# A change to a kernel

A Trainium2 kernel in Tile. Each change is traced through the code before it is run; then its result is given, and at the end why.

## The inputs

From the reference program:

~~~python
D_MODEL = 1024
BATCH = 1
SEQ = 2048
DEPTH = 1
MIX_WIDTH = D_MODEL
GLA_WIDTH = MIX_WIDTH // 2
GLA_HEADS = 4
GLA_DV = GLA_WIDTH // GLA_HEADS
GLA_DK = GLA_DV // 2
GLA_KEY_WIDTH = GLA_HEADS * GLA_DK
GATE_RANK = 16
GATE_TAU = 16.0
CHUNK = 64
FNET_WIDTH = MIX_WIDTH - GLA_WIDTH
FNET_GROUPS = 4
FNET_GDIM = FNET_WIDTH // FNET_GROUPS
LN_EPS = 1e-5
RMS_EPS = 1e-6
DEEPNORM_ALPHA = (2.0 * DEPTH) ** 0.25
DEEPNORM_BETA = (8.0 * DEPTH) ** -0.25
_SPLITS = [GLA_KEY_WIDTH,
           GLA_KEY_WIDTH,
           GLA_WIDTH,
           GATE_RANK,
           GATE_RANK,
           GLA_WIDTH,
           FNET_WIDTH,
           FNET_WIDTH]
IN_WIDTH = sum(_SPLITS)
_OFFSETS = list(np.cumsum(_SPLITS)[:-1])
kernel_name = "hybrid_gla_fnet_deepnorm_encoder"
_drawn_inputs = setup_inputs
def setup_inputs(seed: int = 0) -> dict:
    key = jax.random.key(seed)
    ks = jax.random.split(key, 12)
    x = jax.random.normal(ks[0], (BATCH, SEQ, D_MODEL), jnp.float32)
    w_in = jax.random.normal(ks[1], (DEPTH, D_MODEL, IN_WIDTH), jnp.float32) * D_MODEL ** -0.5
    v0, v1 = 2 * GLA_KEY_WIDTH, 2 * GLA_KEY_WIDTH + GLA_WIDTH
    w_in = w_in.at[:, :, v0:v1].multiply(DEEPNORM_BETA)
    w_gate_up_fwd = jax.random.normal(ks[2], (DEPTH, GATE_RANK, GLA_KEY_WIDTH), jnp.float32) * GATE_RANK ** -0.5
    b_gate_fwd = jax.random.normal(ks[3], (DEPTH, GLA_KEY_WIDTH), jnp.float32) * 0.1
    w_gate_up_bwd = jax.random.normal(ks[4], (DEPTH, GATE_RANK, GLA_KEY_WIDTH), jnp.float32) * GATE_RANK ** -0.5
    b_gate_bwd = jax.random.normal(ks[5], (DEPTH, GLA_KEY_WIDTH), jnp.float32) * 0.1
    gla_norm_g = 1.0 + 0.02 * jax.random.normal(ks[6], (DEPTH, GLA_WIDTH), jnp.float32)
    w_fnet = jax.random.normal(ks[7], (DEPTH, FNET_GROUPS, FNET_GDIM, FNET_GDIM), jnp.float32) * FNET_GDIM ** -0.5
    w_out = jax.random.normal(ks[8], (DEPTH, MIX_WIDTH, D_MODEL), jnp.float32) * (MIX_WIDTH ** -0.5 * DEEPNORM_BETA)
    ln_g = 1.0 + 0.02 * jax.random.normal(ks[9], (DEPTH, D_MODEL), jnp.float32)
    ln_b = 0.02 * jax.random.normal(ks[10], (DEPTH, D_MODEL), jnp.float32)
    return {"x": x, "w_in": w_in, "w_gate_up_fwd": w_gate_up_fwd, "b_gate_fwd": b_gate_fwd,
            "w_gate_up_bwd": w_gate_up_bwd, "b_gate_bwd": b_gate_bwd, "gla_norm_g": gla_norm_g,
            "w_fnet": w_fnet, "w_out": w_out, "ln_g": ln_g, "ln_b": ln_b}
def setup_inputs(seed=0):
    import zlib
    import numpy as np
    out = dict(_drawn_inputs(seed))
    spreads = {}
    factors = {'w_gate_up_fwd': 4.062,
     'b_gate_fwd': 8.0,
     'w_gate_up_bwd': 3.977,
     'b_gate_bwd': 8.0,
     'gla_norm_g': 8.0,
     'ln_g': 2.85,
     'ln_b': 2.921}
    for name, (base, spread) in spreads.items():
        noise = np.random.default_rng([zlib.crc32(name.encode()), seed]).standard_normal(out[name].shape)
        drawn = base * np.exp(spread * noise) if base else spread * noise
        out[name] = __import__('jax').numpy.asarray(drawn.astype(out[name].dtype))
    for name, factor in factors.items():
        out[name] = (out[name] * factor).astype(out[name].dtype)
    return out
~~~

## The kernel

This version passes the check below. Parts that the changes do not touch are left out, as marked.

~~~python
import math
from contextlib import ExitStack
import numpy as np
import concourse.bass as bass
import concourse.tile as tile
from concourse import mybir
F32 = mybir.dt.float32
F32R = mybir.dt.float32r
BF16 = mybir.dt.bfloat16
U8 = mybir.dt.uint8
I32 = mybir.dt.int32
AF = mybir.ActivationFunctionType
ALU = mybir.AluOpType
PSUM = bass.MemoryType.PSUM
DRAM = bass.MemoryType.DRAM
P = 128
SEQ = 2048
DM = 1024
KB = DM // P
BLK = 256
NBLK = SEQ // BLK
NCH = SEQ // P
H = 4
TAU = 16.0
ALPHA = 2.0 ** 0.25
LN_EPS = 1e-5
RMS_EPS64 = 64e-6
MID = 63
WARM = 11
LIMIT = 28.0
NS = 6
LAST = ((0, 1), (0, 2), (0, 6), (0, 5), (0, 3), (1, 1), (1, 6), (0, 7), (1, 7), (0, 4), (1, 4), (1, 5), (1, 3), (1, 2))
CAP = (LIMIT + 1.0) * TAU
def f32(ap):
    return ap.bitcast(F32)
class Kern:
    def __init__(self, tc, ctx, a):
        self.tc, self.nc, self.ctx, self.a = tc, tc.nc, ctx, a
    def pool(self, name, bufs=1, space=None, ctx=None):
        kw = {} if space is None else {"space": space}
        return (ctx or self.ctx).enter_context(self.tc.tile_pool(name=name, bufs=bufs, **kw))
    def split(self, hi, lo, src, lo_eng=None, hi_eng=None):
        nc = self.nc
        if hi_eng is None:
            nc.scalar.copy(out=hi, in_=src)
        else:
            hi_eng.tensor_copy(out=hi, in_=src)
        return (lo_eng or nc.vector).tensor_tensor(out=lo, in0=src, in1=f32(hi), op=ALU.subtract)
    def load_w(self, tag, src, nkb, cols, eng=None):
        nc = self.nc
        w = self.wpool.tile([P, 2, nkb, cols], F32R, name=tag + "_w", tag=tag)
        for k in range(nkb):
            for c in range(0, cols, 512):
                cs = slice(c, c + 512)
                raw = self.xpool.tile([P, 512], F32, name="wraw", tag="wraw", bufs=4)
                nc.sync.dma_start(out=raw, in_=src[:, k, cs])
                self.split(w[:, 0, k, cs], w[:, 1, k, cs], raw, eng, eng)
        return w
    def load_x(self, b, lo_eng=None):
        nc = self.nc
        halves = []
        for hf in range(2):
            raw = self.xpool.tile([P, 4, BLK], F32, name="xraw", tag="xraw", bufs=2)
            self.x_dma = nc.sync.dma_start(out=raw, in_=self.a["xt"][b, :, 4 * hf:4 * hf + 4, :])
            t = self.xpool.tile([P, 2, 4, BLK], F32R, name="xhl", tag="xhl", bufs=4)
            self.x_lo = self.split(t[:, 0], t[:, 1], raw, lo_eng)
            halves.append(t)
        return halves
    def proj_t(self, ps, xh, w, c0):
        for k in range(KB):
            x = xh[k // 4]
            for i, (s, m) in enumerate(((0, 0), (0, 1), (1, 0))):
                mm = self.nc.tensor.matmul(ps, w[:, s, k, c0:c0 + P], x[:, m, k % 4, :],
                                           start=(k == 0 and i == 0), stop=(k == KB - 1 and i == 2))
        return mm
    def proj_n(self, ps, xh, w, t, c0, cols, ks=range(KB)):
        for k in ks:
            x = xh[k // 4]
            for i, (s, m) in enumerate(((0, 0), (0, 1), (1, 0))):
                self.nc.tensor.matmul(ps, x[:, s, k % 4, t * P:(t + 1) * P], w[:, m, k, c0:c0 + cols],
                                      start=(k == 0 and i == 0), stop=(k == KB - 1 and i == 2))
    def ps(self, tag, shape, bufs):
        return self.psum.tile(shape, F32, name=tag, tag=tag, bufs=bufs)
    def mm(self, shape):
        return self.ps("mm", shape, 4)
    def pa(self, shape):
        return self.ps("pa", shape, 2)
    def pg(self, shape):
        return self.ps("pg", shape, 2)
    def run(self):
# ... lines 91 to 95 left out
        self.u_d = d.tile([P, NCH, 512], F32, name="u_d")
        self.zf_d = [d.tile([P, 4, BLK], F32, name=f"zf_d{b}") for b in range(NBLK)]
        self.zg_d = [d.tile([P, 4, BLK], F32, name=f"zg_d{b}") for b in range(NBLK)]
        self.mf_d = d.tile([P, 4, SEQ], F32, name="mf_d")
        self.q_d = [d.tile([P, 4, BLK], F32, name=f"q_d{b}") for b in range(NBLK)]
        self.qr_d = [d.tile([P, 2, BLK], F32, name=f"qr_d{b}") for b in range(NBLK)]
        self.kr_d = [d.tile([P, 2, BLK], F32, name=f"kr_d{b}") for b in range(NBLK)]
        self.oi_d = [d.tile([P, 2, 512], F32, name=f"oi_d{b}") for b in range(NBLK)]
# ... lines 104 to 112 left out
    def open_main(self, ctx):
        self.mctx = ctx
        self.wpool = self.pool("wts", ctx=ctx)
        self.xpool = self.pool("xs", ctx=ctx)
    def phase1(self):
        nc, a = self.nc, self.a
        V, G = nc.vector, nc.gpsimd
        ADD, SUB = ALU.add, ALU.subtract
        with ExitStack() as ctx:
            wt = {}
            big = [self.wpool.tile([P, 4, 2, 4, BLK], F32R, name=t + "_s", tag=t) for t in ("wC", "wB")]
# ... lines 124 to 126 left out
            for j, c in enumerate((1, 2)):
                wt[1, c] = [self.fpool.tile([P, 4, BLK], F32R, name="w4", tag=f"h{2 * j + i}") for i in range(2)]
            src = (a["w_u"], a["w_zf"])
            def w_split(u, c, raw):
                self.split(wt[u, c][0], wt[u, c][1], raw)
            ts = [[self.fpool.tile([P, 2, BLK], F32, name="ws", tag=f"t{2 - 2 * u + h}") for h in range(2)]
                  + [self.xpool.tile([P, 2, BLK], F32, name="ws", tag="wraw", bufs=4) for h in range(2)] for u in range(2)]
            def w_half(u, c, o):
                for h in range(2):
                    ks = slice(2 * h, 2 * h + 2)
                    self.split(wt[u, c][0][:, ks], wt[u, c][1][:, ks], ts[u][2 * o + h])
            def w_prep(rp):
                RW = {}
                def load(u, qs):
                    for q in qs:
                        RW[u, q] = rp.tile([P, 4, BLK], F32, name="raww", tag="raww", bufs=6)
                        nc.sync.dma_start(out=RW[u, q], in_=src[u][:, q // 2 * 4:q // 2 * 4 + 4, q % 2 * BLK:(q % 2 + 1) * BLK])
                load(0, (0, 2, 1, 3))
                load(1, (0, 2))
                for u in range(2):
                    T = ts[u]
                    r = lambda q, h: RW[u, q][:, 2 * h:2 * h + 2]
                    def sub(o, x, y):
                        V.tensor_tensor(out=o, in0=x, in1=y, op=SUB)
# ... lines 151 to 170 left out
            def w_late():
                t = self.wpool.tile([P, 4, 2, 4, BLK], F32R, name="wA_s", tag="wA")
                for j, c in enumerate(((0, 7), (1, 7), (0, 4), (1, 4))):
                    wt[c] = [t[:, j, i] for i in range(2)]
                for c, o in ((7, 0), (4, 1)):
                    for u in (1, 0):
                        w_half(u, c, o)
            self.gn = self.const.tile([P, 4], F32, name="gn")
            def zg_first(rp):
                w = self.wzg = self.wpool.tile([P, 2, KB, 512], F32R, name="wA_w", tag="wA")
                xh = [[self.xpool.tile([P, 2, 4, BLK], F32R, name="xhl", tag="xhl", bufs=4) for _ in range(2)] for _ in range(2)]
                ps = {}
                def load(dst, src, hi, lo):
                    nc.sync.dma_start(out=dst, in_=src)
                    self.split(hi, lo, dst)
                def raw():
                    return rp.tile([P, 4, BLK], F32, name="raww", tag="raww", bufs=6)
                def mms(bs, cs, ks):
                    for k in ks:
                        for b in bs:
                            for c in cs:
                                if k == 0:
                                    ps[b, c] = self.pa([P, BLK]) if b and c > 1 else self.mm([P, BLK])
                                for i, (s, m) in enumerate(((0, 0), (0, 1), (1, 0))):
                                    nc.tensor.matmul(ps[b, c], w[:, s, k, c * P:(c + 1) * P], xh[b][k // 4][:, m, k % 4],
                                                     start=(k == 0 and i == 0), stop=(k == KB - 1 and i == 2))
                for hf in range(2):
                    xr = self.xpool.tile([P, 4, BLK], F32, name="xraw", tag="xraw", bufs=2)
# ... lines 199 to 221 left out
            def zg_out(b, c, ps, zp, n=1):
                zs = zp.tile([P, 2, BLK], F32, name="zs", tag=f"t{c}")
                nc.scalar.activation(out=zs[:, 0:n], in_=ps, func=AF.Silu)
                nc.scalar.activation(out=zs[:, 0:n], in_=zs[:, 0:n], func=AF.Copy, scale=self.gn[:, c:c + 1])
                for i in range(n):
                    nc.sync.dma_start(out=self.zg_d[b + i][:, c], in_=zs[:, i])
            steps = [(pr, q) for pr in range(1, NBLK // 2) for q in range(4)]
            xq = {}
            def load_q(i):
                if i >= len(steps):
                    return
                pr, q = steps[i]
                raw = self.xpool.tile([P, 2, 2, BLK], F32, name="xraw", tag="xraw", bufs=2)
                for b in range(2):
                    nc.sync.dma_start(out=raw[:, :, b], in_=a["xt"][2 * pr + b, :, 2 * q:2 * q + 2, :])
                t = self.xpool.tile([P, 2, 2, 2, BLK], F32R, name="xhl", tag="xhl", bufs=4)
                self.split(t[:, 0], t[:, 1], raw)
                xq[i] = t
# ... lines 240 to 271 left out
            def slot(dt=F32R):
                i = cnt[0] % NS
                cnt[0] += 1
                return (self.xpool if i < 4 else st).tile([P, 2, 4, BLK], dt, name="x", tag="xhl" if i < 4 else "xh2",
                                                          bufs=4 if i < 4 else NS - 4)
            def quad_x(p, q):
                return a["xt"][2 * p + q // 2][:, q % 2 * 4:q % 2 * 4 + 4]
            def x_raw(p, q, load=True):
                i = cnt[1] % 4
                cnt[1] += 1
                t = (self.xpool if i < 2 else st).tile([P, 4, BLK], F32, name="xraw", tag="xraw", bufs=2)
                if load:
                    nc.sync.dma_start(out=t, in_=quad_x(p, q))
                return t
            def x_split(x, c, raw):
                if c not in x:
                    x[c] = slot()
                self.split(x[c][:, 0], x[c][:, 1], raw)
            def x_sum(o, i, j, op=SUB):
                V.tensor_tensor(out=o, in0=i, in1=j, op=op)
# ... lines 292 to 305 left out
            def x_prep(p, x):
                a11 = x_raw(p, 0)
                x_split(x, 1, a11)
                yield
                a12 = x_raw(p, 1)
                x_split(x, 2, a12)
                yield
                yield from x_rest(x, a11, a12, x_raw(p, 2), x_raw(p, 3))
            ORDER = (6, 5, 3, 7, 4)
            def product(u, c, x):
                ps = self.mm([P, 2, BLK])
                w, xc = wt[u, c], [x[c][:, i] for i in range(2)]
                s_, m_ = (xc, w) if u == 0 else (w, xc)
                for i in range(2):
                    for k in range(4):
                        for j, (s, m) in enumerate(((0, 0), (0, 1), (1, 0))):
                            nc.tensor.matmul(ps[:, i], s_[s][:, k, i * P:(i + 1) * P], m_[m][:, k],
                                             start=(k == 0 and j == 0), stop=(k == 3 and j == 2))
                return ps
            acc = {}
            def tmp(p, u, n):
                acc[p, u, n] = (st if u else self.fpool).tile([P, 2, BLK], F32, name=f"t{u}{n}", tag=f"t{n}")
            def store(u, n, p, i, j):
                t = acc.pop((p, u, n))
                if u:
                    self.last_silu = nc.scalar.activation(out=t, in_=t, func=AF.Silu)
                    nc.sync.dma_start(out=self.zf_d[2 * p + i][:, 2 * j:2 * j + 2], in_=t)
                else:
                    nc.sync.dma_start(out=self.u_d[:, 4 * p + 2 * i:4 * p + 2 * i + 2, j * BLK:(j + 1) * BLK], in_=t)
            def run(u, c, p, x):
                ps = product(u, c, x)
                T = lambda n: acc[p, u, n]
# ... lines 338 to 386 left out
            NP = NBLK // 2
# ... lines 388 to 392 left out
            for p in range(NP):
# ... lines 394 to 399 left out
                for n, (u, c, _) in enumerate(seq):
# ... lines 401 to 405 left out
                    if p == NP - 1 and (u, c) == (1, 4):
                        self.fw = self.wpool.tile([P, 56, P], F32, name="fw", tag="wA")
# ... lines 408 to 412 left out
    def fft_load(self, g):
        u = self.fw[:, 16 * (g % 2):16 * (g % 2) + 16]
        n = 4 if g == 0 else NCH
        for b in range(0, NCH, n):
            self.nc.sync.dma_start(out=u[:, b:b + n], in_=self.u_d[:, b:b + n, g * P:(g + 1) * P])
    def consts(self):
        nc, a = self.nc, self.a
        ident = self.ident = self.const.tile([P, P], F32, name="ident")
        nc.sync.dma_start(out=ident, in_=a["ident"])
        mf = self.mf = self.const.tile([P, P], F32, name="mf")
        nc.sync.dma_start(out=mf, in_=a["maskf"])
        mb = self.mb = self.const.tile([P, 512], U8, name="mb")
# ... lines 425 to 427 left out
        wgr = self.xpool.tile([97, 512], F32, name="wgr", tag="wraw", bufs=4)
        wg = self.wg = self.const.tile([98, 512], F32R, name="wg")
        wgl = self.xpool.tile([97, 512], F32R, name="wgl", tag="wraw", bufs=4)
# ... lines 431 to 435 left out
        wlo_d = self.dram.tile([1, 512], F32, name="wlo_d")
        nc.sync.dma_start(out=wlo_d, in_=f32(wgl[96:97]))
        nc.sync.dma_start(out=f32(wg[97:98]), in_=wlo_d)
    def phase2(self):
        nc, a = self.nc, self.a
        with ExitStack() as ctx:
            fp = self.pool("p2", ctx=ctx)
            yps = [self.pool("p2y" + i, ctx=ctx) for i in "01"]
            cw = self.xpool.tile([P, 768], F32, name="cw", tag="xraw", bufs=2)
# ... lines 445 to 447 left out
            wcs = [[self.fpool.tile([P, 512], F32R, name="wcs", tag=f"t{2 * i + j}") for j in range(2)] for i in range(2)]
# ... lines 449 to 453 left out
            def fft(g, out):
                V = nc.vector
# ... lines 456 to 467 left out
                def stt(out, x, s, y, op=ALU.add):
                    V.scalar_tensor_tensor(out=out, in0=x, scalar=float(s), in1=y, op0=ALU.mult, op1=op)
                def tt(out, x, y, op):
                    V.tensor_tensor(out=out, in0=x, in1=y, op=op)
                ADD, SUB = ALU.add, ALU.subtract
                e, o = eo[:, 0:8], eo[:, 8:16]
                F, D = tm[:, 0:4], tm[:, 4:8]
                tt(F, e[:, 0:4], e[:, 4:8], ADD)
                tt(D, e[:, 0:4], e[:, 4:8], SUB)
                BR = lambda k: bb[:, k]
                BI = lambda k: bb[:, 8 + k]
# ... lines 479 to 490 left out
                A = tm[:, 0:3]
                B = tm[:, 3:6]
# ... lines 493 to 514 left out
                for i, (lo, st) in enumerate(((1, 1), (3, 1), (5, 1), (0, 7))):
                    t = self.fpool.tile([P, 2, 4, P], F32R, name="bhl", tag=f"h{i}")
# ... lines 517 to 526 left out
            et = self.wpool.tile([P, 2, 9, 384], F32R, name="et", tag="wB")
            def et_load(ks):
                for k in ks:
                    raw = self.xpool.tile([P, 384], F32, name="eraw", tag="wraw", bufs=4)
                    nc.sync.dma_start(out=raw, in_=a["etab"][:, k])
                    self.split(et[:, 0, k], et[:, 1, k], raw)
                    yield
            def prelude():
                yield from fft(0, bt0)
                yield from et_load((1, 2, 3, 4, 5))
                yield next(nf1)
                yield from et_load((6, 7, 0, 8))
                yield next(nf1)
                yield next(nf1)
            def qk_block(b, xh):
                for c0, d in ((256, self.kr_d[b]), (0, self.qr_d[b])):
                    ps = self.mm([P, 2, BLK])
                    for i in range(2):
                        self.qk_mm = self.proj_t(ps[:, i], xh, self.wqk, c0 + i * P)
                        if i == 0:
                            yield
                    qe = yps[1].tile([P, 2, BLK], F32, name="qe", tag="qe", bufs=2)
                    self.last_ev = nc.scalar.copy(out=qe, in_=ps)
                    nc.scalar.dma_start(out=d, in_=qe)
                    yield
            def stage2(g, bt, ks):
                yhl = fp.tile([P, 2, 2, 256], F32R, name="yhl", tag="yhl", bufs=2)
# ... lines 554 to 570 left out
            def mixdown(g, ks, yhl, yv):
# ... lines 572 to 588 left out
                qs = fp.tile([P, 2, P], F32, name="qs", tag="qs")
# ... lines 590 to 594 left out
            def gate_f(g, yf):
                for b in range(NBLK):
                    zf = yps[1].tile([P, BLK], F32, name="zfl", tag="zfl", bufs=4)
                    nc.sync.dma_start(out=zf, in_=self.zf_d[b][:, g, :])
                    yb = yf[:, b * BLK:(b + 1) * BLK]
                    (nc.gpsimd if g < 3 else nc.vector).tensor_tensor(out=yb, in0=yb, in1=zf, op=ALU.mult)
                    if b % 2:
                        bs = slice((b - 1) * BLK, (b + 1) * BLK)
                        nc.sync.dma_start(out=self.mf_d[:, g, bs], in_=yf[:, bs])
            def fnet_pe():
# ... lines 605 to 613 left out
                for g in range(4):
                    nb = [] if g else nb1
                    nf = nf1 if g == 0 else fft(g + 1, nb) if g < 3 else iter(())
                    yf = yps[g % 2].tile([P, SEQ], F32, name="yf", tag="yf")
# ... lines 618 to 635 left out
            def qk_all():
                xn = self.x0
                for b in range(NBLK):
                    xh = xn
                    if b + 1 < NBLK:
                        xn = self.load_x(b + 1)
                    yield from qk_block(b, xh)
            ga, gb = qk_all(), fnet_pe()
            def wvg_load():
                w = self.wvg = self.wpool.tile([P, 2, KB, 544], F32R, name="wA_w", tag="wA")
                raws = []
                for k in range(KB + 4):
                    if 0 < k <= KB:
                        raw = self.xpool.tile([P, 512], F32, name="wraw", tag="wraw", bufs=4)
                        nc.sync.dma_start(out=raw, in_=a["w_vg"][:, k - 1, 0:512])
                        raws.append((raw, w[:, 0, k - 1, 0:512], w[:, 1, k - 1, 0:512]))
                    elif k == 0:
                        raw = self.xpool.tile([P, KB, 32], F32, name="wraw", tag="wraw", bufs=4)
# ... lines 654 to 675 left out
    def phase3(self):
        nc, a = self.nc, self.a
        V = nc.vector
        S = self.wpool.tile([P, NCH, 512], F32, name="S", tag="wC")
# ... lines 680 to 682 left out
        cmid = self.const.tile([P, NCH, 4], F32, name="cmid")
        cend = self.const.tile([P, NCH, 4], F32, name="cend")
        cst = self.const.tile([P, NCH, 4], F32, name="cst")
        alpha = self.const.tile([P, NCH, 4], F32, name="alpha")
# ... lines 687 to 692 left out
        with ExitStack() as ctx:
            ga = self.pool("p3a", ctx=ctx)
            gp = self.pool("p3", ctx=ctx)
            rst = ga.tile([P, 2, 512], U8, name="rst")
# ... lines 697 to 700 left out
            one = ga.tile([P, 1], F32, name="one")
            nc.gpsimd.memset(one, 1.0)
            def gate_evac(pg_, t, rn):
                sl = pg_[:, 240:272]
                nc.scalar.copy(out=rn[:, t, 0:32].bitcast(F32R), in_=sl)
                self.rn_ev = nc.scalar.copy(out=rn[:, t, 64:96].bitcast(F32R), in_=sl)
                V.tensor_tensor(out=rn[:, t, 32:64].bitcast(F32R), in0=sl, in1=rn[:, t, 0:32], op=ALU.subtract)
            state = {}
            def pw_part(xh, t, blk, ks=range(KB)):
                if ks[0] == 0:
                    blk["pw"] = self.mm([P, 272])
                pw = blk["pw"]
                self.proj_n(pw, xh, wvg, t, 272, 272, ks)
                if ks[-1] < KB - 1:
                    return
                v = ga.tile([P, 512], F32, name="v", tag="v", bufs=5)
                blk["v"].append(v)
                gate_evac(pw, t, blk["rn"])
                nc.scalar.copy(out=v[:, 272:512], in_=pw[:, 0:240])
            def pv_part(xh, t, blk, pv=None, ks=range(KB)):
                if pv is None:
                    pv = self.mm([P, 272])
                self.proj_n(pv, xh, wvg, t, 0, 272, ks)
                if ks[-1] == KB - 1:
                    nc.scalar.copy(out=blk["v"][t][:, 0:272], in_=pv)
                return pv
            def gate_t(blk):
                rn = blk["rn"]
                tp = self.mm([P, 2, P])
                R = blk["R"] = ga.tile([98, BLK], F32R, name="R", tag="R", bufs=1)
                nc.vector.memset(f32(R[96:98]), 1.0)
                for t in range(2):
                    nc.tensor.transpose(tp[0:96, t], rn[:, t], ident)
                return nc.scalar.copy(out=R[0:96], in_=tp[0:96].rearrange("p t j -> p (t j)"))
            def gates(b, blk):
                R = blk["R"]
                pool = gp if b % 2 else ga
                g = pool.tile([P, 4, BLK], F32, name="g", tag="g")
# ... lines 739 to 750 left out
            def gates1(b, blk):
                pool = gp if b % 2 else ga
                zs, g = blk.pop("z")
                for z, gi in zs:
                    nc.scalar.activation(out=gi, in_=gi, func=AF.Ln, bias=one, scale=1.0)
                    V.scalar_tensor_tensor(out=gi, in0=z, scalar=0.0, in1=gi, op0=ALU.min, op1=ALU.subtract)
                c = pool.tile([P, 4, BLK], F32, name="c", tag="c")
                g2 = g.rearrange("p h t -> p (h t)")
                c2 = c.rearrange("p h t -> p (h t)")
                r2 = rst.rearrange("p t s -> p (t s)")
                V.tensor_tensor_scan(out=c2[0:64], data0=r2[0:64], data1=g2[0:64], initial=0.0,
                                     op0=ALU.mult, op1=ALU.add)
                V.tensor_tensor_scan(out=c2[64:128, ::-1], data0=r2[64:128, ::-1], data1=g2[64:128, ::-1], initial=0.0,
                                     op0=ALU.mult, op1=ALU.add)
                c8 = c.rearrange("p h (t j) -> p (h t) j", j=P)
                g8 = g.rearrange("p h (t j) -> p (h t) j", j=P)
                blk["gc"] = g, c, g8, c8
            def gates2(b, blk):
                g, c, g8, c8 = blk["gc"]
                cv = c.rearrange("p h (t j) -> p t h j", j=P)
                cs_ = slice(2 * b, 2 * b + 2)
                nc.scalar.copy(out=cmid[:, cs_], in_=cv[:, :, :, MID])
                for o, f, r in ((cend, P - 1, 0), (cst, 0, P - 1)):
                    nc.scalar.copy(out=o[0:64, cs_], in_=cv[0:64, :, :, f])
                    nc.scalar.copy(out=o[64:128, cs_], in_=cv[64:128, :, :, r])
                V.tensor_tensor(out=g8, in0=c8, in1=c8[:, :, MID:MID + 1].broadcast_to([P, 8, P]), op=ALU.subtract)
                self.clip_ev = V.tensor_scalar(out=g8, in0=g8, scalar1=-CAP, scalar2=CAP, op0=ALU.max, op1=ALU.min)
            def gates3(b, blk):
                g, c, g8, c8 = blk["gc"]
                eq = c
                nc.scalar.activation(out=eq, in_=g, func=AF.Exp, scale=1.0 / TAU)
                nc.scalar.activation(out=g, in_=g, func=AF.Exp, scale=-1.0 / TAU)
                blk["eq"], blk["ek"] = eq, g
                scaled(blk)
                alphas(b)
                if b < NBLK - 1:
                    nc.sync.dma_start(out=self.q_d[b], in_=blk["q"])
            def qk_load(b, blk):
                blk["q"] = self.px.tile([P, 4, BLK], F32, name="qp", tag="qp", bufs=2)
                blk["kr"] = gp.tile([P, 4, BLK], F32, name="kr", tag="kr")
                for o, d in ((blk["q"], self.qr_d[b]), (blk["kr"], self.kr_d[b])):
                    for dr in range(2):
                        nc.sync.dma_start(out=o[64 * dr:64 * dr + 64].rearrange("d (i p) t -> d i p t", p=2),
                                          in_=d.rearrange("(p d) i t -> d i p t", p=2))
            def scaled(blk):
                V.tensor_tensor(out=blk["q"], in0=blk["q"], in1=blk["eq"], op=ALU.mult)
                self.sc_ev = V.tensor_tensor(out=blk["ek"], in0=blk["kr"], in1=blk["ek"], op=ALU.mult)
                blk["k"] = blk["ek"]
            def gla_a(b, t, blk):
                gla_s(b, t, blk)
                gla_m(blk)
            def gla_s(b, t, blk):
                q, k = blk["q"], blk["k"]
                ts_ = slice(t * P, (t + 1) * P)
                af = self.pa([P, 4, P])
                ab = self.pa([P, 4, P])
                for h in range(4):
                    nc.tensor.matmul(af[:, h], k[0:64, h, ts_], q[0:64, h, ts_], start=True, stop=True)
                    nc.tensor.matmul(ab[:, h], k[64:128, h, ts_], q[64:128, h, ts_], start=True, stop=True)
                kt = self.pg([P, 4, P])
                for h in range(4):
                    nc.tensor.transpose(kt[:, h], k[:, h, ts_], ident)
                ks = gp.tile([P, 4, P], F32, name="ks", tag="ks", bufs=2)
                self.ks_ev = nc.scalar.copy(out=ks, in_=kt)
                blk["sc"] = af, ab, ks
            def gla_m(blk):
                af, ab, ks = blk.pop("sc")
                at = gp.tile([P, 4, P], F32, name="at", tag="at", bufs=2)
                V.tensor_tensor(out=at, in0=af, in1=mf.rearrange("p (o i) -> p o i", o=1).broadcast_to([P, 4, P]), op=ALU.mult)
                self.at_ev = V.copy_predicated(at.rearrange("p h i -> p (h i)"), mb, ab.rearrange("p h i -> p (h i)"))
                blk["ak"].append((at, ks))
            def gla_b(b, t, blk, fuse=False):
                n = 2 * b + t
                (at, ks), v = blk["ak"][t], blk["v"][t]
                if t == 0:
                    blk["oi"] = self.px.tile([P, 2, 512], F32, name="oi", tag="oi", bufs=2)
                up = self.pg([P, 512])
                for h in range(4):
                    nc.tensor.matmul(up[:, h * P:(h + 1) * P], ks[:, h], v[:, h * P:(h + 1) * P], start=True, stop=True)
                if n + 1 < NCH:
                    nc.scalar.copy(out=S[0:64, n + 1], in_=up[0:64])
                if n > 0:
                    nc.scalar.copy(out=S[64:128, n - 1], in_=up[64:128])
                op = self.pg([P, 512])
                for h in range(4):
                    nc.tensor.matmul(op[:, h * P:(h + 1) * P], v[:, h * P:(h + 1) * P], at[:, h], start=not fuse or h == 0, stop=not fuse)
                if fuse:
                    blk["op"] = op
                    return
                self.oi_ev = nc.scalar.copy(out=blk["oi"][:, t], in_=op)
                if t == 1 and b < NBLK - 1:
                    nc.sync.dma_start(out=self.oi_d[b], in_=blk["oi"])
            def alphas(b):
                n0, n1 = 2 * b, 2 * b + 1
                lo = max(n0 - 1, 0)
                for o in (cend, cst):
                    V.tensor_tensor(out=o[:, n0:n0 + 2], in0=o[:, n0:n0 + 2], in1=cmid[:, n0:n0 + 2], op=ALU.subtract)
                tf = gp.tile([P, 2, 4], F32, name="tf", tag="tf", bufs=2)
                m = n1 - lo
                V.tensor_tensor(out=tf[0:64, 0:m], in0=cend[0:64, lo:n1], in1=cmid[0:64, lo + 1:n1 + 1], op=ALU.add)
                V.tensor_tensor(out=tf[64:128, 0:m], in0=cend[64:128, lo + 1:n1 + 1], in1=cmid[64:128, lo:n1], op=ALU.add)
                nc.scalar.activation(out=alpha[0:64, lo:n1], in_=tf[0:64, 0:m], func=AF.Exp, scale=1.0 / TAU)
                nc.scalar.activation(out=alpha[64:128, lo + 1:n1 + 1], in_=tf[64:128, 0:m], func=AF.Exp, scale=1.0 / TAU)
            def after(*evs):
                es = ExitStack()
                for e in evs:
                    es.enter_context(self.tc.issue_after(e.ins))
                return es
            wof = self.wof_load()
            prev, old, xn = None, None, self.load_x(0)
            for b in range(NBLK):
                xh = xn
                blk = {"v": [], "ak": [], "rn": ga.tile([P, 2, 96], F32, name="rn", tag="rn")}
# ... lines 864 to 902 left out
                if b > 1:
                    gla_a(b - 1, 0, prev)
                    with after(self.ks_ev, self.at_ev):
                        gates1(b, blk)
                elif b == 0:
                    gates1(b, blk)
                pv = pv_part(xh, 1, blk, None, range(5))
                if b > 1:
                    gla_b(b - 1, 0, prev)
                pv_part(xh, 1, blk, pv, range(5, KB))
                if b == 1:
                    gla_a(0, 0, prev)
                    with after(self.ks_ev, self.at_ev):
                        gates1(b, blk)
                elif b:
                    gla_s(b - 1, 1, prev)
                    if b < NBLK - 1:
                        gla_m(prev)
                old, prev = prev, blk
            b = NBLK
            h15, h14 = self.head[NCH - 1], self.head[NCH - 2]
            self.outp(h15, [4, 5, 6, 7], (0,))
            with after(self.ks_ev):
                gates2(b - 1, prev)
            with after(self.clip_ev):
                gla_m(old)
            with after(self.ks_ev):
                gates3(b - 1, prev)
            self.outp(h15, [4, 5, 6, 7], (1,))
            gla_b(b - 2, 1, old)
            self.chain_f(2 * b - 3, 2 * b - 1)
            gla_a(b - 1, 0, prev)
            with after(self.sc_ev, self.ks_ev):
                self.wog = self.load_w("wA", a["w_out"][:, 0:4], 4, 1024)
            self.outp(h14, [4, 5, 6, 7], (0,))
            gla_a(b - 1, 1, prev)
            gla_b(b - 1, 0, prev)
            nc.sync.dma_start(out=prev["oi"][:, 1].rearrange("p (h j) -> p h j", h=4), in_=self.zg_d[b - 1][:, :, P:2 * P])
            self.chain_f(2 * b - 1, 2 * b)
            self.find_range(gp)
            gla_b(b - 1, 1, prev, True)
    def find_range(self, gp):
        V, nc = self.nc.vector, self.nc
        fl = gp.tile([P, NCH * 4], F32, name="fl")
        V.scalar_tensor_tensor(out=fl, in0=self.cend.rearrange("p n h -> p (n h)"), scalar=-1.0,
                               in1=self.cst.rearrange("p n h -> p (n h)"), op0=ALU.mult, op1=ALU.max)
        fm = gp.tile([P, 2], F32, name="fm")
        V.tensor_reduce(out=fm[:, 0:1], in_=fl, axis=mybir.AxisListType.X, op=ALU.max)
        V.tensor_scalar(out=fm[:, 1:2], in0=fm[:, 0:1], scalar1=LIMIT * TAU, scalar2=None, op0=ALU.is_gt)
        fs = self.pg([1, 1])
        one = gp.tile([P, 1], F32, name="fone")
        V.memset(one, 1.0)
        nc.tensor.matmul(fs, fm[:, 1:2], one, start=True, stop=True)
        self.flag = self.const.tile([1, 1], I32, name="flag")
        V.tensor_copy(out=self.flag, in_=fs)
    def p4_start(self, last=None):
        a = self.a
        self.blks = {}
        if last:
            self.blks[NBLK - 1] = last
        else:
            for _ in self.wof_load():
                pass
        self.p4_load(NBLK - 1)
        self.head = {n: self.p4_head(n) for n in (NCH - 1, NCH - 2)}
        if not last:
            self.wog = self.load_w("wA", a["w_out"][:, 0:4], 4, 1024)
    def wof_load(self):
        nc = self.nc
        w = self.wof = self.wpool.tile([P, 2, 4, 1024], F32R, name="wB_w", tag="wB")
        for k in range(4):
            raws = []
            for c in (0, 512):
                raw = self.xpool.tile([P, 512], F32, name="wraw", tag="wraw", bufs=4)
# ... lines 977 to 985 left out
    def p4_load(self, b):
        nc = self.nc
        d = self.blks.setdefault(b, {})
        mf = d["mf"] = self.xpool.tile([P, 4, BLK], F32, name="mf4", tag="xraw", bufs=2)
        nc.sync.dma_start(out=mf, in_=self.mf_d[:, :, b * BLK:(b + 1) * BLK])
        if "q" not in d:
            d["q"] = self.px.tile([P, 4, BLK], F32, name="qp4", tag="qp", bufs=2)
            nc.sync.dma_start(out=d["q"], in_=self.q_d[b])
            d["oi"] = self.px.tile([P, 2, 512], F32, name="oi4", tag="oi", bufs=2)
            nc.sync.dma_start(out=d["oi"], in_=self.oi_d[b])
    def general(self):
        reg = self.nc.values_load(self.flag[0:1, 0:1], min_val=0, max_val=P)
        with self.tc.If(reg > 0):
# ... lines 999 to 1002 left out
            with ExitStack() as ctx:
                self.open_main(ctx)
                self.px = self.pool("px0", ctx=ctx)
                self.S = self.wpool.tile([P, NCH, 512], F32, name="S0", tag="wC")
# ... lines 1007 to 1011 left out
    def general_head(self, gp, h):
        nc, a = self.nc, self.a
        V = nc.vector
        wq = gp.tile([P, KB, 2, 64], F32, name="gwq", tag="gwq")
        wk = gp.tile([P, KB, 2, 64], F32, name="gwk", tag="gwk")
        wv = gp.tile([P, KB, P], F32, name="gwv", tag="gwv")
        wl = gp.tile([P, KB, 32], F32, name="gwl", tag="gwl")
        wz = gp.tile([33, P], F32, name="gwz", tag="gwz")
# ... lines 1020 to 1026 left out
        one = gp.tile([P, 1], F32, name="gone", tag="gone")
        V.memset(one, 1.0)
        q, k, v, al = [gp.tile([P, SEQ], F32, name=f"g{c}", tag=f"g{c}") for c in "qkva"]
        lr = gp.tile([33, BLK], F32, name="glr", tag="glr")
        V.memset(lr[32:33], 1.0)
        for b in range(NBLK):
            bs = slice(b * BLK, (b + 1) * BLK)
            x = gp.tile([P, KB, BLK], F32, name="gx", tag="gx", bufs=2)
# ... lines 1035 to 1046 left out
            g = gp.tile([P, BLK], F32, name="gg", tag="gg")
# ... lines 1048 to 1052 left out
        vd = self.dram.tile([P, SEQ], F32, name=f"vd{h}")
        od = self.dram.tile([P, SEQ], F32, name=f"od{h}")
        nc.sync.dma_start(out=vd, in_=v)
        with self.tc.For_i(0, P, 1) as i:
            s = gp.tile([P, SEQ], F32, name="gs", tag="gs")
            st = gp.tile([P, SEQ], F32, name="gst", tag="gst")
            row = gp.tile([1, SEQ], F32, name="grow", tag="grow")
# ... lines 1060 to 1071 left out
        o = gp.tile([P, SEQ], F32, name="go", tag="gs")
# ... lines 1073 to 1075 left out
    def chain_step(self, dst, src, n, dr):
        ds = slice(64 * dr, 64 * dr + 64)
        S = self.S
        E = self.nc.gpsimd
        E.tensor_tensor(out=S[ds, dst], in0=S[ds, dst], in1=S[ds, src], op=ALU.add)
        d3 = S[ds, dst].rearrange("p (h v) -> p h v", h=4)
        al = self.alpha[ds, n].rearrange("p (h o) -> p h o", o=1).broadcast_to([64, 4, P])
        E.tensor_tensor(out=d3, in0=d3, in1=al, op=ALU.mult)
    def chain_f(self, n0, n1):
        for n in range(max(n0 - 1, 0), min(n1 - 1, NCH - 1)):
            if n + 1 < NCH:
                self.chain_step(n + 1, n, n, 0)
    def p4_head(self, n):
        t = n % 2
        mix = self.xpool.tile([P, 2, 8, P], F32R, name="mix", tag="xhl", bufs=4)
        self.split(mix[:, 0, 4:8], mix[:, 1, 4:8], self.blks[n // 2]["mf"][:, :, t * P:(t + 1) * P])
        return {"mix": mix}
    def outp(self, c, ebs, halves=(0, 1), cuts=((0, 512), (512, 512)), get=None):
        nc = self.nc
        w = self.wof if ebs[0] >= 4 else self.wog
        if ebs[0] >= 4:
            c.setdefault("y", []).extend(((get or self.mm)([P, cuts[i][1]]), *cuts[i]) for i in halves)
        for y, lo, m in c["y"][halves[0]:halves[-1] + 1]:
            for eb in ebs:
                for i, (s, v) in enumerate(((0, 0), (0, 1), (1, 0))):
                    nc.tensor.matmul(y, c["mix"][:, s, eb], w[:, v, eb % 4, lo:lo + m],
                                     start=(eb == 4 and i == 0), stop=(eb == 3 and i == 2))
    def phase4(self):
        nc, a = self.nc, self.a
        V = nc.vector
        with ExitStack() as ctx:
            p4 = self.pool("p4", ctx=ctx)
            lng = p4.tile([P, DM], F32, name="lng")
            lnb = p4.tile([P, DM], F32, name="lnb")
            nc.sync.dma_start(out=lng, in_=a["ln_g"].broadcast_to([P, DM]))
            nc.sync.dma_start(out=lnb, in_=a["ln_b"].broadcast_to([P, DM]))
            ones = p4.tile([P, P], F32R, name="ones")
            nc.vector.memset(f32(ones), 1.0 / P)
            e1 = p4.tile([P, 2], F32, name="e1")
            nc.vector.memset(e1[:, 0:1], RMS_EPS64)
            nc.vector.memset(e1[:, 1:2], LN_EPS)
            zgm = {}
            def prep(n):
                b, t = n // 2, n % 2
                ts_ = slice(t * P, (t + 1) * P)
                if t == 1 and b not in self.blks:
                    self.p4_load(b)
                d = self.blks[b]
                fuse = n == NCH - 1 and "op" in d
                if "zg" not in d:
                    d["zg"] = p4.tile([P, 4, BLK], F32, name="zg4", tag="zg4", bufs=1)
# ... lines 1127 to 1129 left out
                xr = p4.tile([P, DM], F32, name="xr", tag="xr", bufs=2)
# ... lines 1131 to 1138 left out
                o = p4.tile([P, 512], F32, name="o4", tag="o4", bufs=2)
                sq = p4.tile([P, 512], F32, name="sq", tag="sq", bufs=2)
# ... lines 1141 to 1144 left out
                for h in range(4):
                    hs = slice(h * P, (h + 1) * P)
                    nc.tensor.matmul(ip[:, hs], self.S[:, n, hs], qp[:, h], start=not fuse, stop=not fuse or h == 3)
                if fuse:
                    nc.scalar.activation(out=sq, in_=ip, func=AF.Square)
                    V.tensor_copy(out=o, in_=ip)
                else:
                    V.tensor_tensor(out=o, in0=ip, in1=oi, op=ALU.add)
                    nc.scalar.activation(out=sq, in_=o, func=AF.Square)
                shl = p4.tile([P, 2, 512], F32R, name="shl", tag="shl", bufs=1)
                self.split(shl[:, 0], shl[:, 1], sq)
                c.update(o=o, zg=zg, xr=xr, sq=sq, shl=shl, n=n)
                return c
            def norm(c):
                ms = self.pg([P, 512])
                nc.tensor.matmul(ms, ones, c["shl"][:, 0], start=True, stop=False)
                nc.tensor.matmul(ms, ones, c["shl"][:, 1], start=False, stop=True)
                rs, o, zg, mix = c["sq"], c["o"], c["zg"], c["mix"]
                nc.scalar.activation(out=rs, in_=ms, func=AF.Ln, bias=e1[:, 0:1], scale=1.0)
                self.rs = nc.scalar.activation(out=rs, in_=rs, func=AF.Exp, scale=-0.5)
                V.tensor_tensor(out=o, in0=o, in1=rs, op=ALU.mult)
                o3 = o.rearrange("p (h j) -> p h j", h=4)
                zgm[c["n"]] = (V if c["n"] >= NCH - 2 else nc.gpsimd).tensor_tensor(out=zg, in0=o3, in1=zg, op=ALU.mult)
                self.split(mix[:, 0, 0:4], mix[:, 1, 0:4], zg)
            def finish(n, c):
                xr = c["xr"]
                r = p4.tile([P, DM], F32, name="r", tag="r", bufs=2)
                st = p4.tile([P, 4, 6], F32, name="st", tag="st", bufs=2)
                w = min(m for _, _, m in c["y"])
                for y, lo, m in c["y"]:
                    hs = slice(lo, lo + m)
                    V.scalar_tensor_tensor(out=r[:, hs], in0=xr[:, hs], scalar=ALPHA, in1=y, op0=ALU.mult, op1=ALU.add)
                    for i in range(lo // w, (lo + m) // w):
                        V.bn_stats(out=st[:, i], in_=r[:, i * w:i * w + w])
                mv = p4.tile([P, 4], F32, name="mv", tag="mv", bufs=2)
                V.bn_aggr(out=mv[:, 0:2], in_=st[:, 0:DM // w])
                nc.scalar.activation(out=mv[:, 2:3], in_=mv[:, 1:2], func=AF.Ln, bias=e1[:, 1:2], scale=1.0)
                nc.scalar.activation(out=mv[:, 2:3], in_=mv[:, 2:3], func=AF.Exp, scale=-0.5)
                V.scalar_tensor_tensor(out=mv[:, 3:4], in0=mv[:, 0:1], scalar=-1.0, in1=mv[:, 2:3], op0=ALU.mult, op1=ALU.mult)
                if n == 0:
                    for hf in range(2):
                        hs = slice(hf * 512, hf * 512 + 512)
                        V.scalar_tensor_tensor(out=r[:, hs], in0=r[:, hs], scalar=mv[:, 0:1], in1=lng[:, hs],
                                               op0=ALU.subtract, op1=ALU.mult)
                        V.scalar_tensor_tensor(out=r[:, hs], in0=r[:, hs], scalar=mv[:, 2:3], in1=lnb[:, hs],
                                               op0=ALU.mult, op1=ALU.add)
                        nc.sync.dma_start(out=a["out"][n * P:(n + 1) * P, hs], in_=r[:, hs])
                    return
                nc.scalar.activation(out=r, in_=r, func=AF.Identity, bias=mv[:, 3:4], scale=mv[:, 2:3])
                V.tensor_tensor(out=r, in0=r, in1=lng, op=ALU.mult)
                nc.gpsimd.tensor_tensor(out=r, in0=r, in1=lnb, op=ALU.add)
                nc.sync.dma_start(out=a["out"][n * P:(n + 1) * P, :], in_=r)
# ... lines 1197 to 1251 left out
def kernel(**inputs):
# ... lines 1253 to 1256 left out
    for name, arr in _layout(inputs).items():
        key = f"in_{name}_dram"
        arrays[key] = arr
        aps[name] = nc.dram_tensor(key, arr.shape, mybir.dt.from_np(arr.dtype), kind="ExternalInput").ap()
    aps["out"] = nc.dram_tensor("out_0_dram", (SEQ, DM), F32, kind="ExternalOutput").ap()
# ... lines 1262 to 1267 left out
~~~

## The check

Each version is built for the chip and then run in the instruction-level simulator with its race detector on. The run must end, and the outputs must be finite and agree with the reference within bounds. A version can fail by a data race, a semaphore race, a deadlock, NaN or inf, wrong values, a read of memory that it has not written, or a refusal by the build. The simulator fills memory that was never written with NaN and refuses most reads of bytes that still belong to an earlier tile. Tile gives a tile its slot at its first write; tiles of one tag take their slots in the order in which the code first writes them, while other ready work may be reordered; a deadlock over slots is found when the kernel is built.

## Change 1, to the kernel above

~~~diff
--- before.py
+++ after.py
@@ -773,16 +773,23 @@
                 for o, f, r in ((cend, P - 1, 0), (cst, 0, P - 1)):
                     nc.scalar.copy(out=o[0:64, cs_], in_=cv[0:64, :, :, f])
                     nc.scalar.copy(out=o[64:128, cs_], in_=cv[64:128, :, :, r])
-                V.tensor_tensor(out=g8, in0=c8, in1=c8[:, :, MID:MID + 1].broadcast_to([P, 8, P]), op=ALU.subtract)
-                self.clip_ev = V.tensor_scalar(out=g8, in0=g8, scalar1=-CAP, scalar2=CAP, op0=ALU.max, op1=ALU.min)
-            def gates3(b, blk):
+                if b < NBLK - 1:
+                    middle(blk)
+            def middle(blk, t=None):
                 g, c, g8, c8 = blk["gc"]
-                eq = c
-                nc.scalar.activation(out=eq, in_=g, func=AF.Exp, scale=1.0 / TAU)
-                nc.scalar.activation(out=g, in_=g, func=AF.Exp, scale=-1.0 / TAU)
-                blk["eq"], blk["ek"] = eq, g
-                scaled(blk)
-                alphas(b)
+                hs = slice(0, 8) if t is None else slice(t, 8, 2)
+                n = 8 if t is None else 4
+                V.tensor_tensor(out=g8[:, hs], in0=c8[:, hs], in1=c8[:, hs, MID:MID + 1].broadcast_to([P, n, P]), op=ALU.subtract)
+                self.clip_ev = V.tensor_scalar(out=g8[:, hs], in0=g8[:, hs], scalar1=-CAP, scalar2=CAP, op0=ALU.max, op1=ALU.min)
+            def gates3(b, blk, t=None):
+                g, c, g8, c8 = blk["gc"]
+                hs = slice(0, 8) if t is None else slice(t, 8, 2)
+                nc.scalar.activation(out=c8[:, hs], in_=g8[:, hs], func=AF.Exp, scale=1.0 / TAU)
+                nc.scalar.activation(out=g8[:, hs], in_=g8[:, hs], func=AF.Exp, scale=-1.0 / TAU)
+                blk["eq"], blk["ek"] = c, g
+                scaled(blk, slice(0, BLK) if t is None else slice(t * P, t * P + P))
+                if t is None:
+                    alphas(b)
                 if b < NBLK - 1:
                     nc.sync.dma_start(out=self.q_d[b], in_=blk["q"])
             def qk_load(b, blk):
@@ -792,9 +799,10 @@
                     for dr in range(2):
                         nc.sync.dma_start(out=o[64 * dr:64 * dr + 64].rearrange("d (i p) t -> d i p t", p=2),
                                           in_=d.rearrange("(p d) i t -> d i p t", p=2))
-            def scaled(blk):
-                V.tensor_tensor(out=blk["q"], in0=blk["q"], in1=blk["eq"], op=ALU.mult)
-                self.sc_ev = V.tensor_tensor(out=blk["ek"], in0=blk["kr"], in1=blk["ek"], op=ALU.mult)
+            def scaled(blk, ts):
+                q, kr, eq, ek = (blk[i][:, :, ts] for i in ("q", "kr", "eq", "ek"))
+                V.tensor_tensor(out=q, in0=q, in1=eq, op=ALU.mult)
+                self.sc_ev = V.tensor_tensor(out=ek, in0=kr, in1=ek, op=ALU.mult)
                 blk["k"] = blk["ek"]
             def gla_a(b, t, blk):
                 gla_s(b, t, blk)
@@ -924,14 +932,19 @@
             self.outp(h15, [4, 5, 6, 7], (0,))
             with after(self.ks_ev):
                 gates2(b - 1, prev)
-            with after(self.clip_ev):
-                gla_m(old)
-            with after(self.ks_ev):
-                gates3(b - 1, prev)
+                middle(prev, 0)
+                with after(self.clip_ev):
+                    gla_m(old)
+                with after(self.at_ev):
+                    gates3(b - 1, prev, 0)
             self.outp(h15, [4, 5, 6, 7], (1,))
             gla_b(b - 2, 1, old)
             self.chain_f(2 * b - 3, 2 * b - 1)
             gla_a(b - 1, 0, prev)
+            with after(self.sc_ev, self.ks_ev):
+                middle(prev, 1)
+                gates3(b - 1, prev, 1)
+                alphas(b - 1)
             with after(self.sc_ev, self.ks_ev):
                 self.wog = self.load_w("wA", a["w_out"][:, 0:4], 4, 1024)
             self.outp(h14, [4, 5, 6, 7], (0,))
@@ -1095,11 +1108,13 @@
         w = self.wof if ebs[0] >= 4 else self.wog
         if ebs[0] >= 4:
             c.setdefault("y", []).extend(((get or self.mm)([P, cuts[i][1]]), *cuts[i]) for i in halves)
+        seq = [(eb, s, v) for eb in ebs for s, v in ((0, 0), (0, 1), (1, 0))]
+        if ebs[0] == 0:
+            seq.sort(key=lambda e: e[1])
         for y, lo, m in c["y"][halves[0]:halves[-1] + 1]:
-            for eb in ebs:
-                for i, (s, v) in enumerate(((0, 0), (0, 1), (1, 0))):
-                    nc.tensor.matmul(y, c["mix"][:, s, eb], w[:, v, eb % 4, lo:lo + m],
-                                     start=(eb == 4 and i == 0), stop=(eb == 3 and i == 2))
+            for i, (eb, s, v) in enumerate(seq):
+                nc.tensor.matmul(y, c["mix"][:, s, eb], w[:, v, eb % 4, lo:lo + m],
+                                 start=(ebs[0] == 4 and i == 0), stop=(ebs[0] == 0 and i == len(seq) - 1))
     def phase4(self):
         nc, a = self.nc, self.a
         V = nc.vector
@@ -1164,7 +1179,7 @@
                 self.rs = nc.scalar.activation(out=rs, in_=rs, func=AF.Exp, scale=-0.5)
                 V.tensor_tensor(out=o, in0=o, in1=rs, op=ALU.mult)
                 o3 = o.rearrange("p (h j) -> p h j", h=4)
-                zgm[c["n"]] = (V if c["n"] >= NCH - 2 else nc.gpsimd).tensor_tensor(out=zg, in0=o3, in1=zg, op=ALU.mult)
+                zgm[c["n"]] = (V if c["n"] >= NCH - 3 else nc.gpsimd).tensor_tensor(out=zg, in0=o3, in1=zg, op=ALU.mult)
                 self.split(mix[:, 0, 0:4], mix[:, 1, 0:4], zg)
             def finish(n, c):
                 xr = c["xr"]
~~~

### Trace

1. The diff, hunk by hunk.
   - `gates2` keeps the `cmid`, `cend`, `cst` copies and calls `middle(blk)` only for `b < NBLK - 1`.
   - `middle(blk, t)` is new. It subtracts and clips on `g8`/`c8`, either whole or on chunks `slice(t, 8, 2)`.
   - `gates3` gains `t`, writes exponentials of `g8[:, hs]` into `c8[:, hs]` and `g8[:, hs]`, and calls `alphas(b)` only when `t is None`.
   - `scaled` takes a time slice of `q`, `kr`, `eq`, `ek`.
   - The tail of phase 3 runs `middle(prev, 0)`, `gla_m(old)`, `gates3(b - 1, prev, 0)`. After `gla_a(b - 1, 0, prev)` it runs `middle(prev, 1)`, `gates3(b - 1, prev, 1)`, `alphas(b - 1)`.
   - `outp` flattens its matmul order, sorts it for `ebs[0] == 0`, and changes the start and stop tests.
   - `norm` moves the `zg` multiply of chunk 13 from the Pool engine to the Vector engine.

2. Indexing of the halves. `c8 = c.rearrange("p h (t j) -> p (h t) j", j=P)` has 8 rows, row 2h + t. `slice(0, 8, 2)` gives rows 0, 2, 4, 6 and `slice(1, 8, 2)` gives 1, 3, 5, 7, four in each case, matching `n = 4` in `broadcast_to([P, n, P])`. In `c` these rows are columns t*128 to t*128+127 of each head, the same bytes as `[:, :, t*P:t*P+P]` in `scaled`. With `t=None` the rows are 0 to 7 and `ts` is 0:256, the former work. Shapes agree as [128, 4, 128].

3. Does the first half destroy an input of the second? `gates3(7, prev, 0)` writes exp into even rows of `c8`, MID column included. `middle(prev, 1)` reads odd rows and their own MID column only. The copies in `gates2` took `cv[:, :, :, MID]` and the two end columns of both chunks beforehand. Nothing needed is overwritten.

4. Attention on the first half. `gla_a(7, 0, prev)` reads `k[..., 0:128]` and `q[..., 0:128]`, both written by `scaled` with `slice(0, 128)`. `blk["k"]` is bound there. The transposes use `k[:, h, ts_]` with the same columns. `gla_a(7, 1, prev)` comes after `gates3(7, prev, 1)`, so columns 128 to 255 have a writer too. Closed.

5. Edges of `issue_after`. The outer block hangs work on `ks_ev` of `gla_s(6, 1)`. `gla_m(old)` hangs on the clip, and `gates3(…, 0)` on the new `at_ev`, made by that `gla_m`. The second group hangs on `sc_ev` of half 0 and `ks_ev` of `gla_s(7, 0)`, both already traced. Every edge points backwards, and no new tile tag appears except that `tf` is allocated later in its own order. No cycle shows.

6. The moved `alphas`. Who needs its result in between? Old tail order: `gates3(7)` with `alphas(7)`, then `gla_b(6, 1, old)`, then `self.chain_f(2 * b - 3, 2 * b - 1)`. New tail order: `gates3(7, prev, 0)` without alphas, `gla_b(6, 1, old)`, `chain_f`, `gla_a(7, 0)`, and only then `alphas(7)`.

7. The chain by hand. With b = 8 the call is `chain_f(13, 15)`. `range(max(12, 0), min(14, 15))` yields n = 12 and n = 13. Each calls `chain_step(n + 1, n, n, 0)`, which reads `self.alpha[ds, n]` with `ds` = 0:64. So `alpha[0:64, 12]` and `alpha[0:64, 13]` are both read.

8. Which call writes those cells? `alphas(b)` writes `alpha[0:64, lo:n1]` with `lo = 2b - 1`, `n1 = 2b + 1`.
   - b = 0: lo = 0, n1 = 1, cell 0.
   - b = 1: cells 1 and 2.
   - b = 6: lo = 11, n1 = 13, cells 11 and 12.
   - b = 7: lo = 13, n1 = 15, cells 13 and 14.

   Cell 12 is ready from block 6. Cell 13 comes only from `alphas(7)`, because its `tf` adds `cend[13]` and `cmid[14]`, and chunk 14 belongs to block 7. No printed line writes `alpha[0:64, 13]` earlier.

9. Could dependency tracking still put the write first? Dependencies follow program order. The multiply in `chain_step(14, 13, 13, 0)` is traced before the Exp activation that writes columns 13:15 of `alpha`, so the later write becomes a write after a read and must wait for the Pool multiply. The scheduler may reorder only work without such a tie, so the read always precedes the write.

10. What lies in those bytes? `alpha` is `self.const.tile([P, NCH, 4], F32, name="alpha")`, a single named tile. Other columns are already written, so the tile has its slot; the four floats of column 13 on partitions 0 to 63 have not been. The lines just after the allocation are left out, so an initial fill there cannot be excluded; none is printed and the passing order had no need of one. Unfilled, the bytes hold the simulator's NaN pattern. The Pool multiply reads them into `S[0:64, 14]`. A fill would instead leave a wrong decay factor for chunk 14 and, through n = 14, chunk 15.

11. The later `chain_f(15, 16)` gives n = 14 only and reads `alpha[0:64, 14]`, now written by `alphas(7)`. It does not redo step 13, so nothing repairs `S[0:64, 14]`. `find_range` reads `cend` and `cst` after `alphas(7)` subtracted `cmid`, so the flag is computed on correct values.

12. `outp`. For `[4, 5, 6, 7]` the sequence is unchanged: start at (4, 0, 0), no stop. For a call starting at 0, the stable sort puts all `mix` high terms before the low ones; each of the 12 products for four blocks appears once. `start` is false and stop falls on the last. The Trainium skill's page "PSUM — Partial Sum Buffer" says only the first matmul of a group clears the written bits, which still holds. Hidden callers in `phase4` may pass other lists; the printed lines do not show that.

13. `zg` on the Vector engine for chunk 13: inputs `o3` and `zg` are SBUF F32 tiles of equal shape, legal there. The following split depends on it as before.

14. Weighing: the halves, edges and matmul reordering hold in printed lines. The late `alphas(7)` leaves `alpha[0:64, 13]` unwritten when `chain_step(14, 13, 13, 0)` reads it, on every schedule. The forecast is a read of never-written memory; NaN spreading into state 14 is the same fault seen later, and wrong values would need an unseen fill.

Verdict before the run: it reads memory that it has not written, or goes out of bounds (chance of passing: 3 in 100).

### Result

The version read memory that it had not written, or went out of bounds.

~~~text
RuntimeError: Attempt to read data for sbuf tensor alpha_4521 (id: 344) accessed memory that's uninitialized
~~~

## Trying a fix

Step 8 found this fault: alpha_4521 is the tile `alpha`, and the bytes are likely its column 13 on partitions 0 to 63, read by `chain_f(13, 15)`. The repair puts `alphas(b - 1)` before that call, where `gates2` has already filled `cmid`, `cend` and `cst`.

~~~diff
--- before.py
+++ after.py
@@ -938,4 +938,5 @@
                 with after(self.at_ev):
                     gates3(b - 1, prev, 0)
+                    alphas(b - 1)
             self.outp(h15, [4, 5, 6, 7], (1,))
             gla_b(b - 2, 1, old)
@@ -945,5 +946,4 @@
                 middle(prev, 1)
                 gates3(b - 1, prev, 1)
-                alphas(b - 1)
             with after(self.sc_ev, self.ks_ev):
                 self.wog = self.load_w("wA", a["w_out"][:, 0:4], 4, 1024)
~~~

`alphas(7)` now writes columns 13 and 14 before the chain reads column 13, and it still runs once, so `cmid` is subtracted once. It needs nothing from either half of `middle` or `gates3`. The two edges in force, on `ks_ev` and `at_ev`, point to earlier work, and `tf` keeps its two buffers. The remaining risk is a second fault in left-out callers of `outp` or in the halved gates. Chance of passing: 90 in 100.

The patched version passed the check.

The pass confirms that `alphas(b - 1)` ahead of `chain_f(13, 15)` removes the refused read; the patched version was not run on a chip. The patch cures the fault. It gives up only the deferral of `alphas(7)` past `gla_a(7, 0, prev)`; the halved gates stay. The `outp` order and the moved `zg` multiply were never tested alone, so neither is proven by itself.

## Why change 1 failed

Two rules decide: the check refuses most reads of memory that was never written, the Pool multiply's read here among them, and Tile takes the order of a read and a write from the program, so a write traced later cannot supply an earlier read. Before the change, the unconditional `alphas(b)` in `gates3` protected these lines.

On a chip (not run), the code would multiply `S[0:64, 14]` by whatever bytes column 13 held, a wrong decay, so a run would be harmed too.

The trace in hindsight. The forecast was right. Steps 6 to 8 decided it, and recounted they hold.

Step 10 left open an initial fill in the lines omitted after the allocation; the message settles that part of `alpha` was unwritten. Step 12 left open the hidden callers of `outp`. The patched version keeps the reordered `outp` and passes, so that doubt closes for the simulator's check. The halving of `middle`, `gates3` and `scaled` also stands there and passes.

To carry over. When a per-block step is split in two and one call inside it is deferred, list the cells that call writes and check every consumer between its old and new place, at the real loop indices.
